# A change to a kernel

A Trainium2 kernel in raw Bass. Each change is traced through the code before it is run; then its result is given, and at the end why.

## The inputs

From the reference program:

~~~python
D_MODEL = 1024
BATCH = 1
SEQ = 256
DEPTH = 2
N_A_LAYERS = DEPTH // 2
N_B_LAYERS = DEPTH - N_A_LAYERS
NSA_HEADS = 16
NSA_HEAD_DIM = D_MODEL // NSA_HEADS
NSA_KV_GROUPS = 2
NSA_HEADS_PER_GROUP = NSA_HEADS // NSA_KV_GROUPS
NSA_KV_WIDTH = NSA_KV_GROUPS * NSA_HEAD_DIM
NSA_GATE_WIDTH = 3 * NSA_HEADS
NSA_IN_WIDTH = D_MODEL + 6 * NSA_KV_WIDTH + NSA_GATE_WIDTH
CMP_BLOCK = 32
CMP_STRIDE = 16
CMP_MLP_HIDDEN = 128
SLC_BLOCK = 64
SLC_TOPK = 16
WINDOW = 512
NSA_Q_BLOCK = 64
FORCE_BONUS = 1000.0
DIFF_HEADS = 8
DIFF_HEAD_DIM = D_MODEL // (2 * DIFF_HEADS)
DIFF_V_DIM = 2 * DIFF_HEAD_DIM
DIFF_Q_BLOCK = 128
ROPE_THETA = 500000.0
ROPE_FRACTION = 4
D_FF = 2816
DEEPNORM_ALPHA = (2 * DEPTH) ** 0.25
DEEPNORM_BETA = (8 * DEPTH) ** -0.25
NORM_EPS = 1e-5
NEG = -1e30
kernel_name = 'yoco_nsa_diffattn_macaron_deepnorm'
~~~

The reference program's inputs, by name, type and shape:

~~~text
x: float32 [1, 256, 1024]
ffn1_w_gate: float32 [2, 1024, 2816]
ffn1_w_up: float32 [2, 1024, 2816]
ffn1_w_down: float32 [2, 2816, 1024]
ffn2_w_gate: float32 [2, 1024, 2816]
ffn2_w_up: float32 [2, 1024, 2816]
ffn2_w_down: float32 [2, 2816, 1024]
ln_g: float32 [2, 3, 1024]
ln_b: float32 [2, 3, 1024]
a_w_in: float32 [1, 1024, 1840]
a_cmp_pos_k: float32 [1, 32, 64]
a_cmp_w1_k: float32 [1, 2048, 128]
a_cmp_b1_k: float32 [1, 128]
a_cmp_w2_k: float32 [1, 128, 64]
a_cmp_pos_v: float32 [1, 32, 64]
a_cmp_w1_v: float32 [1, 2048, 128]
a_cmp_b1_v: float32 [1, 128]
a_cmp_w2_v: float32 [1, 128, 64]
a_w_out: float32 [1, 1024, 1024]
b_w_kv_shared: float32 [1024, 2048]
b_w_q: float32 [1, 1024, 1024]
b_lambda_q1: float32 [1, 64]
b_lambda_k1: float32 [1, 64]
b_lambda_q2: float32 [1, 64]
b_lambda_k2: float32 [1, 64]
b_subln_g: float32 [1, 128]
b_w_out: float32 [1, 1024, 1024]
~~~

## The kernel

This version passes the check below. Parts that the changes do not touch are left out, as marked.

~~~python
from contextlib import ExitStack
import concourse.bass as bass
from concourse import mybir
F32 = mybir.dt.float32
F32R = mybir.dt.float32r
BF16 = mybir.dt.bfloat16
ALU = mybir.AluOpType
ACT = mybir.ActivationFunctionType
AX = mybir.AxisListType
P = 128
SEQ, D, FF, DEPTH = 256, 1024, 2816, 2
TOKS = SEQ // P
KT = D // P
# ... lines 14 to 18 left out
DIFF_HEADS, DIFF_V = 8, 128
ROT = DH // 4
# ... lines 21 to 29 left out
SLOTS = 4
UNIT = 2048
G_FULL = FF // 512
# ... lines 33 to 42 left out
def attention_jobs(heads_per_turn):
    jobs, turns = [], []
    for tok in range(TOKS):
        for share in range(2):
            h0 = share * heads_per_turn
            per_job = 2 - tok
            sets = [list(range(h, h + per_job)) for h in range(h0, h0 + heads_per_turn, per_job)]
            jobs += [(len(turns), tok, heads, heads is sets[-1]) for heads in sets]
            turns.append((tok, share))
    return jobs, turns
# ... lines 53 to 61 stand in the diff
def ends_turn(jobs, j, turn):
    return j >= 0 and jobs[j][3] and jobs[j][0] == turn
def jobs_through(jobs, turn):
    return sum(job[0] <= turn for job in jobs)
def count_events():
    unit, fill, turn = {}, {}, []
# ... lines 68 to 78 left out
    def pair(*name):
        turn.extend([(*name, 0), (*name, 1)])
    def four(*name):
        turn.extend([(*name, part) for part in range(4)])
    pair("x", "start", 0)
    pair("x", "start", 1)
    for stage in STAGES:
# ... lines 86 to 88 left out
        if stage == "nsa_in":
# ... lines 90 to 93 left out
            for i, _, tr, pv in job_steps(NSA_JOBS):
                if i == 0:
                    pair("q", 1)
                if tr:
                    turn.append(("p", "nsa", i - 2))
                if i == 3:
                    turn.append(("pc",))
                for part in LATE_PARTS["nsa"].get(i, ()):
                    turn.append(("qr", "nsa", 1, part))
                if i in TILE0_DONE["nsa"]:
# ... lines 104 to 121 stand in the diff
    return unit, fill, {name: i for i, name in enumerate(turn)}, {
        name: i for i, name in enumerate([t for t in turn if t[0] in "xh"])}
UNIT_OF, FILL_OF, TURN_OF, SPLIT_OF = count_events()
def units_through(stage, g):
# ... lines 126 to 132 left out
def unit_shape(n):
    stage = [s for s in STAGES if UNIT_OF[s] <= n][-1]
    j = n - UNIT_OF[stage]
    if stage.startswith("ffn"):
        return (4, 512) if j < 4 * G_FULL else (8, HALF) if j < UNITS_GU else (2, D)
    if stage in ("nsa_out", "diff_out"):
        return 2, D
    if stage == "nsa_in" and j in (2, 3):
        return 4, KV_COLS - 512
    return 4, 512
def build_program(nc, x_in, const, squares_in, w_gates, w_ups, w_downs, ln_g, ln_b, w_in, w_out_a,
                  cmp_pos, cmp_w1, cmp_b1, cmp_w2, w_kv, w_q, lambdas, subln_g, w_out_b, out):
    with ExitStack() as ctx:
        def sb(name, shape, dt=F32, scope=ctx):
            return scope.enter_context(nc.sbuf_tensor(name, shape, dt))
        def sem(name):
            return ctx.enter_context(nc.semaphore(name))
        raw = sb("raw", [P, SLOTS, UNIT])
        w_hi = sb("w_hi", [P, SLOTS, UNIT], F32R)
        w_lo = sb("w_lo", [P, SLOTS, UNIT], F32R)
        x = sb("x", [P, TOKS, D])
        y = sb("y", [P, TOKS, D])
        xt_hi = sb("xt_hi", [P, KT, SEQ], F32R)
        xt_lo = sb("xt_lo", [P, KT, SEQ], F32R)
# ... lines 157 to 179 left out
        rms = sb("rms", [P, 3, 4, 4])
        late = ExitStack()
        with late:
# ... lines 183 to 189 left out
            with dif:
                dqs = sb("dqs", [P, 2 * DIFF_HEADS, SEQ], F32R, dif)
                dks = sb("dks", [P, 2, 2 * DIFF_HEADS, SEQ], F32R, dif)
        nsa = ExitStack()
# ... lines 194 to 213 left out
        dq = k_nat
# ... lines 215 to 217 left out
        beside = [v[:, a:a + 2 * DH * h].rearrange("p (h s d) -> p h s d", s=2, d=DH) for v, a, h in (
            (flat(nqs), 0, 4), (flat(nqs), 2048, 4), (flat(w1v).bitcast(F32R), 0, 16), (flat(xt_lo), 0, 16),
            (flat(dqs), 0, 16), (flat(dqs), 2048, 16), (flat(y).bitcast(F32R), 0, 16), (flat(xt_lo), 0, 16))]
        rotated = [kv_a[:, tok, KS:KS + 512].rearrange("p (m g d) -> p m g d", m=2, d=DH)[:, :, 0:2, :]
                   for tok in range(TOKS)] + [v[:, tok, :].rearrange("p (h d) -> p h d", d=DH)
                                              for v in (nq, k_nat, dq) for tok in range(TOKS)]
        turned_probs = y[:, 0, :].rearrange("p (a c) -> p a c", a=2)
        branch = [y[:, 1, 0:512], y[:, 1, 512:1024]]
        acc = ctx.enter_context(nc.psum_tensor("acc", [P, 4, 512], F32))
# ... lines 227 to 233 stand in the diff
        small_in = sem("small_in")
        norm_in = sem("norm_in")
        w1_in = sem("w1_in")
        raw_in = [sem(f"raw_in{i}") for i in range(SLOTS)]
        hi_ready = sem("hi_ready")
        lo_ready = sem("lo_ready")
        unit_used = sem("unit_used")
# ... lines 241 to 243 left out
        acc_free = sem("acc_free")
# ... lines 245 to 247 left out
        tr_free = [sem(f"tr_free{bank}") for bank in range(2)]
        beside_hi = sem("beside_hi")
        beside_ready = sem("beside_ready")
# ... lines 251 to 262 left out
        cs_copied = sem("cs_copied")
        cexp_done = sem("cexp_done")
        gate_exp = sem("gate_exp")
        score_full = sem("score_full")
# ... lines 267 to 272 stand in the diff
        lam_sum = sem("lam_sum")
        lam_exp = sem("lam_exp")
        dve_step = sem("dve_step")
        pool_step = sem("pool_step")
        maps_joined = sem("maps_joined")
        rms_ready = sem("rms_ready")
        squares_summed = sem("squares_summed")
# ... lines 280 to 286 left out
        def weights(buf, n):
            k, c = unit_shape(n)
            return buf[:, n % SLOTS, 0:k * c].rearrange("p (k c) -> p k c", k=k)
# ... lines 290 to 293 left out
        def filled(eng, stage, g, tok):
            if tok == 0:
                eng.wait_ge(tile0_full, TILE0_FILLS[stage, g])
            else:
                eng.wait_ge(unit_used, units_through(stage, g))
        block = ctx.enter_context(nc.Block())
        @block.sync
        def _(sp):
            def load_x(tok):
                sp.dma_start(x[:, tok, :], x_in[tok * P:(tok + 1) * P, :]).then_inc(x_landed[tok], 16)
            def load(n, src, freed=None):
                if freed is not None:
                    sp.wait_ge(lo_ready, freed)
                elif n >= SLOTS:
                    sp.wait_ge(lo_ready, n - SLOTS + 1)
                sp.dma_start(weights(raw, n), src).then_inc(raw_in[n % SLOTS], 16)
            def load_ffn(stage):
# ... lines 311 to 313 left out
                def group(g, peeled):
                    for j, (w, half) in enumerate([(wg, 0), (wg, 1), (wu, 0), (wu, 1)]):
                        src = w[half * 512:(half + 1) * 512, bass.ds(g * 512, 512)].rearrange(
                            "(k p) c -> p k c", p=P)
                        if stage == "ffn0" and peeled and j == 3:
                            load_x(1)
                        load(n0 + j, src, None if peeled else g * 4 + (n0 + j - SLOTS + 1))
                        if stage == "ffn0" and peeled and j == 0:
                            sp.dma_start(squares, squares_in).then_inc(squares_landed, 16)
                            load_x(0)
# ... lines 324 to 350 left out
            for half in range(2):
                sp.wait_ge(half_ready, half + 1)
                cols = slice(half * 512, (half + 1) * 512)
                sp.dma_start(out[P:2 * P, cols], x[:, 1, cols]).then_inc(out_done, 16)
            sp.wait_ge(out_done, 16 * 3)
        @block.gpsimd
        def _(pool):
# ... lines 358 to 362 left out
            pool.wait_ge(raw_in[SLOTS - 1], 16)
# ... lines 364 to 389 left out
            def split_unit(n, quarters=range(4)):
                slot, (k, c) = n % SLOTS, unit_shape(n)
                pool.wait_ge(raw_in[slot], 16 * (n // SLOTS + 1))
                pool.wait_ge(unit_used, n - SLOTS + 1)
                for q in quarters:
                    part = slice(q * k * c // 4, (q + 1) * k * c // 4)
                    hi = w_hi[:, slot, part]
                    link(pool.tensor_copy(hi, raw[:, slot, part]))
                    ins = pool.tensor_tensor(w_lo[:, slot, part], raw[:, slot, part], hi.bitcast(F32), ALU.subtract)
                if q == 3:
# ... lines 400 to 405 stand in the diff
            def heads_of(v, tok, c0, heads):
                return v[:, tok, c0:c0 + heads * DH].rearrange("p (h d) -> p h d", d=DH)
            link(pool.memset(half_pow[:], -0.5))
# ... lines 409 to 414 left out
            for tok in range(TOKS):
                pool.wait_ge(acc_free, FILL_OF["nsa_in", 0, tok] + 1)
# ... lines 417 to 425 left out
            for tok in range(TOKS):
                pool.wait_ge(acc_free, FILL_OF["nsa_in", 1, tok] + 1)
# ... lines 428 to 436 left out
            for tok in range(TOKS):
                pool.wait_ge(acc_free, FILL_OF["kv", 0, tok] + 1)
                if tok:
                    pool.wait_ge(rope_done, 5)
# ... lines 441 to 462 stand in the diff
            inverse_root(4)
            load_norm(5)
            inverse_root(5)
        @block.scalar
        def _(act):
            def split_unit(n, slot, in_count, used):
                act.wait_ge(raw_in[slot], in_count)
                if used is not None:
                    act.wait_ge(unit_used, used)
                k, c = unit_shape(n)
                act.activation(w_hi[:, slot, 0:k * c], raw[:, slot, 0:k * c], ACT.Copy).then_inc(hi_ready, 1)
            def split_units(n0, n1):
                for n in range(n0, min(n1, N_UNITS)):
                    split_unit(n, n % SLOTS, 16 * (n // SLOTS + 1), n - SLOTS + 1 if n >= SLOTS else None)
            def high_part(name, dst):
                act.wait_ge(tr_full, TURN_OF[name] + 1)
                act.activation(dst, trb[:, TURN_OF[name] % 2].rearrange("p (k c) -> p k c", c=P), ACT.Copy).then_inc(
                    tr_hi, 1)
            def copy_turned(name, dst):
                t = TURN_OF[name]
                act.wait_ge(tr_full, t + 1)
                act.activation(dst, trb[:, t % 2].rearrange("p (k c) -> p k c", c=P), ACT.Copy).then_inc(
                    tr_free[t % 2], 1)
            def copy_heads(name, tok, part, dst):
                copy_turned((*name, tok, part), dst[:, 4 * part:4 * part + 4, tok * P:(tok + 1) * P])
            def split_beside(k):
                act.wait_ge(rope_done, k + 1)
                dst, src = beside[k][:, :, 0, :], rotated[k]
                if len(src.shape) == 4:
                    for m in range(2):
                        ins = act.activation(dst[:, 2 * m:2 * m + 2], src[:, m], ACT.Copy)
                else:
                    ins = act.activation(dst, src, ACT.Copy)
                ins.then_inc(beside_hi, 1)
            def x_high(of, tok, parts=range(2)):
                for part in parts:
                    high_part(("x", of, tok, part), xt_hi[:, 4 * part:4 * part + 4, tok * P:(tok + 1) * P])
            def ffn_stage(stage, pending):
                n0, e0, t0 = UNIT_OF[stage], FILL_OF[stage, 0, 0], TURN_OF["h", stage, 0, 0]
                pending()
                def silu(tok, c):
                    act.activation(sil[:, tok, 0:c], acc[:, 2 * tok, 0:c], ACT.Silu).then_inc(silu_done, 1)
                def h_high(t, bank, g, tok, k):
                    act.wait_ge(tr_full, t + 1)
                    act.activation(ht_hi[:, bass.ds(4 * g, k), tok * P:(tok + 1) * P],
                                   trb[:, bank, 0:k * P].rearrange("p (k c) -> p k c", c=P),
                                   ACT.Copy).then_inc(tr_hi, 1)
                with act.Fori(0, G_FULL - 1) as g:
                    act.wait_ge(tile0_full, g + TILE0_FILLS[stage, 0])
                    silu(0, 512)
                    for j in range(4):
                        n = n0 + 4 + j
                        if j == 3:
                            act.wait_ge(unit_used, 4 * g + (n0 + 4))
# ... lines 517 to 538 left out
            def exps(kind, jobs, i, base):
                _, tok, heads, _ = jobs[i]
                width = P * (tok + 1)
                bank = diff_bank[i] if kind == "diff" else score_bank[i % 3]
# ... lines 543 to 546 left out
                for h in heads:
                    for m in range(2):
                        s = bank[:, k * width:(k + 1) * width]
                        p = s if kind == "diff" and m else probs[:, i % 3, k * width:(k + 1) * width]
                        ins = act.activation(p, s, ACT.Exp,
                                             bias=neg_max[:, i % 3, k:k + 1],
                                             accum_out=sums[:, tok, m, h:h + 1])
                        k += 1
                ins.then_inc(exp_done, 1)
            def copy_p(kind, j):
                copy_turned(("p", kind, j), turned_probs[:, j % 2].rearrange("p (k c) -> p k c", c=P))
            def copy_joined(j):
                t = TURN_OF["p", "diff", j]
# ... lines 560 to 581 stand in the diff
            ffn_stage("ffn0", lambda: x_high("start", 1))
            n0 = UNIT_OF["nsa_in"]
            x_high("ffn0", 1)
            split_units(n0 + 4, n0 + 8)
            for k in range(2):
                split_beside(k)
# ... lines 588 to 597 left out
            act.wait_ge(acc_free, FILL_OF["nsa_in", 0, 1] + 1)
# ... lines 599 to 613 left out
                    exps("nsa", NSA_JOBS, i, 0)
# ... lines 615 to 628 left out
            split_units(n0 + 4, n0 + 12)
            ffn_stage("ffn2", lambda: None)
            n0 = UNIT_OF["diff_q"]
            x_high("ffn2", 1)
            for k in range(4, 6):
                split_beside(k)
# ... lines 635 to 665 stand in the diff
            split_units(n0 + 6, n0 + 8)
            ffn_stage("ffn3", lambda: x_high("diff_out", 1))
        @block.vector
        def _(dve):
# ... lines 670 to 674 left out
            def split_unit(n, slot, ready):
                dve.wait_ge(hi_ready, ready)
                k, c = unit_shape(n)
                dve.tensor_tensor(w_lo[:, slot, 0:k * c], raw[:, slot, 0:k * c],
                                  w_hi[:, slot, 0:k * c].bitcast(F32), ALU.subtract).then_inc(lo_ready, 1)
            def split_units(n0, n1):
                for n in range(n0, min(n1, N_UNITS)):
                    split_unit(n, n % SLOTS, n + 1)
            def low_part(name, hi, lo):
                t = TURN_OF[name]
                dve.wait_ge(tr_hi, SPLIT_OF[name] + 1)
                dve.tensor_tensor(lo, trb[:, t % 2].rearrange("p (k c) -> p k c", c=P), hi.bitcast(F32),
                                  ALU.subtract).then_inc(tr_free[t % 2], 1)
            def x_low(of, tok, parts=range(2)):
                for part in parts:
                    at = slice(4 * part, 4 * part + 4), slice(tok * P, (tok + 1) * P)
                    low_part(("x", of, tok, part), xt_hi[:, at[0], at[1]], xt_lo[:, at[0], at[1]])
            def split_beside(k):
                dve.wait_ge(beside_hi, k + 1)
                hi, lo, src = beside[k][:, :, 0, :], beside[k][:, :, 1, :], rotated[k]
                if len(src.shape) == 4:
                    for m in range(2):
                        ins = dve.tensor_tensor(lo[:, 2 * m:2 * m + 2], src[:, m],
                                                hi[:, 2 * m:2 * m + 2].bitcast(F32), ALU.subtract)
                else:
                    ins = dve.tensor_tensor(lo, src, hi.bitcast(F32), ALU.subtract)
                ins.then_inc(beside_ready, 1)
# ... lines 702 to 705 left out
            def norm(stage, tok):
                k = NORM_OF[stage]
                group = G_FULL + 1 if stage.startswith("ffn") else 0
                e = FILL_OF[stage, group, tok]
                filled(dve, stage, group, tok)
                dve.scalar_tensor_tensor(y[:, tok, :], x[:, tok, :], ALPHA,
                                         acc[:, 2 * tok:2 * tok + 2].rearrange("p a c -> p (a c)"),
                                         ALU.mult, ALU.add).then_inc(acc_free, 1)
                dve.wait_ge(acc_free, e + 1)
# ... lines 715 to 725 left out
            def ffn_stage(stage, pending):
# ... lines 727 to 730 left out
                def gated(i, tok, c):
                    dve.wait_ge(silu_done, i + 1)
                    dve.scalar_tensor_tensor(h_nat[:, tok, 0:c], sil[:, tok, 0:c], 0.5, acc[:, 2 * tok + 1, 0:c],
                                             ALU.mult, ALU.mult).then_inc(acc_free, 1)
                def h_low(s, bank, g, tok, k):
                    dve.wait_ge(tr_hi, s + 1)
                    dve.tensor_tensor(ht_lo[:, bass.ds(4 * g, k), tok * P:(tok + 1) * P],
                                      trb[:, bank, 0:k * P].rearrange("p (k c) -> p k c", c=P),
                                      ht_hi[:, bass.ds(4 * g, k), tok * P:(tok + 1) * P].bitcast(F32),
                                      ALU.subtract).then_inc(tr_free[bank], 1)
# ... lines 741 to 804 left out
            def maxima(jobs, i, base, bank):
                _, tok, heads, _ = jobs[i]
# ... lines 807 to 847 left out
            def queries_out(tok):
                filled(dve, "nsa_in", 1, tok)
                dve.tensor_scalar(nq[:, tok, :], acc[:, 2 * tok:2 * tok + 2].rearrange("p a c -> p (a c)"),
                                  DH ** -0.5, None, ALU.mult).then_inc(acc_free, 1)
# ... lines 852 to 879 left out
            def compressed_shift(tok):
# ... lines 881 to 885 left out
                dve.tensor_tensor(cs[:, tok], cs[:, tok], bc(cmax[:, tok, :].unsqueeze(2), P, NSA_HEADS, 16),
                                  ALU.subtract).then_inc(cs_shifted, 1)
# ... lines 888 to 893 left out
            def nsa_mix(turn):
                tok, g = NSA_TURNS[turn]
                h0 = g * 8
                heads = slice(h0, h0 + 8)
                dve.wait_ge(exp_done, jobs_through(NSA_JOBS, turn))
# ... lines 899 to 904 left out
                parts = [(aux[:, 1], csum[:, tok, heads]), (acc[:, 2], share[:, 0, 0:8]), (acc[:, 3], share[:, 1, 0:8])]
                for j, (to, (bank, f)) in enumerate(zip(dst, parts)):
                    if j == 0:
                        dve.wait_ge(cmp_out, turn + 1)
                    if j == 1:
                        dve.wait_ge(turn_full, turn + 1)
# ... lines 911 to 915 left out
                dve.tensor_tensor(o, o, dst[2], ALU.add).then_inc(turn_mixed, 1)
# ... lines 917 to 938 left out
            for tok in range(TOKS):
                filled(dve, "kv", 0, tok)
                dve.tensor_copy(k_nat[:, tok, :], acc[:, 2 * tok:2 * tok + 2].rearrange("p a c -> p (a c)")).then_inc(
                    acc_free, 1)
                split_units(n0 + 4 + 2 * tok, n0 + 6 + 2 * tok)
            for tok in range(TOKS):
                filled(dve, "kv", 1, tok)
                dve.tensor_copy(v_b[:, tok, :], acc[:, 2 * tok:2 * tok + 2].rearrange("p a c -> p (a c)")).then_inc(
# ... lines 947 to 955 left out
            def diff_queries_out(tok):
                filled(dve, "diff_q", 0, tok)
                dve.wait_ge(beside_ready, 5 + tok)
                dve.tensor_scalar(dq[:, tok, :], acc[:, 2 * tok:2 * tok + 2].rearrange("p a c -> p (a c)"),
                                  DH ** -0.5, None, ALU.mult).then_inc(acc_free, 1)
            diff_queries_out(0)
            dve.wait_ge(lam_exp, 1)
            link(dve.tensor_tensor(lam[:, 2:3], lam[:, 1:2], lam[:, 0:1], ALU.subtract))
            dve.tensor_scalar(lam[:, 3:4], lam[:, 2:3], LAMBDA_INIT, None, ALU.subtract)
# ... lines 965 to 996 stand in the diff
                hs = slice(heads[0], heads[-1] + 1)
                dve.wait_ge(exp_done, len(NSA_JOBS) + i + 1)
                link(dve.reciprocal(share[:, 1, hs], sums[:, tok, 1, hs]))
                link(dve.scalar_tensor_tensor(share[:, 0, hs], sums[:, tok, 0, hs], lam[:, 3:4], share[:, 1, hs],
                                              ALU.mult, ALU.mult))
                for k, h in enumerate(heads):
                    first = probs[:, i % 3, 2 * k * width:(2 * k + 1) * width]
                    second = diff_bank[i][:, (2 * k + 1) * width:(2 * k + 2) * width]
                    ins = dve.scalar_tensor_tensor(first, second, share[:, 0, h:h + 1], first, ALU.mult, ALU.add)
                ins.then_inc(maps_joined, 1)
            def diff_sums(turn):
# ... lines 1008 to 1014 stand in the diff
                tok, g = DIFF_TURNS[turn]
                o, to = acc[:, 2 + turn % 2], dq[:, tok, g * 512:(g + 1) * 512]
                dve.wait_ge(rms_pow, turn + 1)
                for k in range(4):
                    at = slice(k * DIFF_V, (k + 1) * DIFF_V)
                    ins = dve.scalar_tensor_tensor(to[:, at], o[:, at], rms[:, 2, turn, k:k + 1], sub_g[:], ALU.mult,
# ... lines 1021 to 1044 stand in the diff
        def _(pe):
            def three(out_ap, s_hi, s_lo, hi, lo, first, last):
                pe.matmul(out_ap, s_hi, hi, start=first, stop=False)
                pe.matmul(out_ap, s_hi, lo, start=False, stop=False)
                return pe.matmul(out_ap, s_lo, hi, start=False, stop=last)
            def columns_unit(n, j, tok, inner=None):
                hi, lo = weights(w_hi, n), weights(w_lo, n)
                cols = hi.shape[2]
                for k in range(4):
                    if inner and k in inner:
                        inner[k]()
                    kt = 4 * (j % 2) + k
# ... lines 1057 to 1066 left out
            def rows_unit(s_hi, s_lo, tiles):
                def emit(n, j, tok, halves=range(2)):
                    hi, lo = weights(w_hi, n), weights(w_lo, n)
                    for k in range(2):
                        kt = 2 * j + k
                        sh, sl = (s[:, kt, tok * P:(tok + 1) * P] for s in (s_hi, s_lo))
                        for c in halves:
                            cols = slice(c * 512, (c + 1) * 512)
                            ins = three(acc[:, 2 * tok + c], sh, sl, hi[:, k, cols], lo[:, k, cols], kt == 0,
                                        kt == tiles - 1)
                    return ins
                return emit
            def run_units(tok, n0, js, emit, ready=None, between=None, inner=None):
                for pos, j in enumerate(js):
# ... lines 1081 to 1083 left out
                    if tok == 0:
                        pe.wait_ge(lo_ready, n + 1 if ready is None else ready + pos)
                    ins = emit(n, j, tok, inner[pos]) if inner and pos in inner else emit(n, j, tok)
                    if tok == 1:
                        ins.then_inc(unit_used, 1)
                return ins
            def turn_blocks(t, bank, blocks, wait):
                if wait is not None:
                    pe.wait_ge(tr_free[bank], wait)
# ... lines 1093 to 1098 left out
            def turn_wide(name, src, parts=range(2)):
                for part in parts:
                    turn((*name, part), [src[:, (4 * part + j) * P:(4 * part + j + 1) * P] for j in range(4)])
            def turn_x(stage, tok):
                pe.wait_ge(x_ready, 2 * NORM_OF[stage] + tok + 1)
                turn_wide(("x", stage, tok), x[:, tok, :])
            def copied(*name):
                t = TURN_OF[name]
                pe.wait_ge(tr_free[t % 2], t // 2 + 1)
            def open_acc(e):
                if e >= 2:
                    pe.wait_ge(acc_free, e - 1)
# ... lines 1111 to 1113 left out
            def group(tok, e, n0, js, emit, between=None, operand=None, inner=None):
                open_acc(e)
                if operand is not None:
                    for part in range(2):
                        copied(*operand, part)
                finish(tok, run_units(tok, n0, js, emit, between=between, inner=inner))
            def ffn_stage(stage, turn_rest, operand, next_x):
                n0, e0, t0 = UNIT_OF[stage], FILL_OF[stage, 0, 0], TURN_OF["h", stage, 0, 0]
                def turn_h(g, tok, k):
                    pe.wait_ge(acc_free, 2 * g + (e0 + tok + 1))
# ... lines 1124 to 1128 left out
                with pe.Fori(0, G_FULL - 1) as g:
                    pe.wait_ge(acc_free, 2 * g + e0)
# ... lines 1131 to 1133 left out
                    pe.wait_ge(acc_free, 2 * g + (e0 + 1))
# ... lines 1135 to 1148 left out
                for i, js in enumerate(DOWN_GROUPS):
# ... lines 1150 to 1159 left out
                    if stage == "ffn3" and i == len(DOWN_GROUPS) - 1:
                        for half in range(2):
                            for j in js:
                                ins = emit(n0 + UNITS_GU + j, j, 1, [half])
                                if half:
                                    ins.then_inc(unit_used, 1)
# ... lines 1166 to 1181 left out
            def scores(jobs, i, bank, q_t, key_t):
                _, tok, heads, _ = jobs[i]
# ... lines 1184 to 1197 left out
            def values(kind, jobs, j, v_of, width, first, per_turn):
                turn_no, tok, heads, last = jobs[j]
# ... lines 1200 to 1229 left out
            def turn_kr(m):
                pe.wait_ge(beside_ready, 2)
# ... lines 1232 to 1255 left out
            def turn_q(tok):
                pe.wait_ge(acc_free, FILL_OF["nsa_in", 1, tok] + 1)
                turn_wide(("q", tok), nq[:, tok, :])
            def turn_heads(name, tok, part, k):
                pe.wait_ge(beside_ready, k + 1)
                turn((*name, tok, part), [beside[k][:, 4 * part + j].rearrange("p s d -> p (s d)").bitcast(F32)
                                          for j in range(4)])
# ... lines 1263 to 1283 left out
            def nsa_first(turn_no):
                tok, g = NSA_TURNS[turn_no]
                if turn_no:
                    pe.wait_ge(turn_read, turn_no)
# ... lines 1288 to 1293 left out
            pe.wait_ge(acc_free, e + 3)
            for i, sc, tr, pv in job_steps(NSA_JOBS):
# ... lines 1296 to 1304 left out
                if sc:
                    if i >= 3:
                        pe.wait_ge(exp_done, i - 2)
# ... lines 1308 to 1324 left out
                if i in TILE0_DONE["nsa"]:
                    half = TILE0_DONE["nsa"].index(i)
                    pe.wait_ge(turn_mixed, half + 1)
# ... lines 1328 to 1332 left out
            group(1, e + 1, n0, range(4), columns_unit, None, ("x", "ffn1", 1))
            group(0, e + 2, n0 + 4, range(4), columns_unit)
            group(1, e + 3, n0 + 4, range(4), columns_unit)
            ffn_stage("ffn2", lambda: None, ("x", "ffn1"), True)
            n0, e = UNIT_OF["diff_q"], FILL_OF["diff_q", 0, 0]
            def swap_keys(parts):
# ... lines 1339 to 1358 stand in the diff
                for h in heads:
                    for kb in range(tok + 1):
                        ins = pe.matmul(acc[:, 2 + turn_no % 2, (h % 4) * DIFF_V:(h % 4 + 1) * DIFF_V],
# ... lines 1362 to 1374 stand in the diff
                for c in range(2):
                    cols = slice(c * 512, (c + 1) * 512)
                    ins = three(acc[:, c], xt_hi[:, kt, 0:P], xt_lo[:, kt, 0:P], weights(w_hi, n)[:, kt % 2, cols],
                                weights(w_lo, n)[:, kt % 2, cols], kt == 0, kt == KT - 1)
# ... lines 1379 to 1399 stand in the diff
                    pe.wait_ge(maps_joined, i - 1)
# ... lines 1401 to 1421 stand in the diff
    c = np.zeros((P, C_COLS), np.float32)
    q = np.arange(P)
    squares = np.concatenate([np.eye(P), np.where(q[None, :] <= q[:, None], 0.0, NEG)], 1).astype(np.float32)
    half = ROT // 2
    inv = np.float32(500000.0) ** (-np.arange(half, dtype=np.float32) * np.float32(2.0) / np.float32(ROT))
    ang = np.arange(SEQ, dtype=np.float32)[:, None] * inv[None, :].astype(np.float32)
    for tok in range(TOKS):
# ... lines 1429 to 1475 left out
~~~

## The check

Each version is built for the chip and then run in the instruction-level simulator with its race detector on. The run must end, and the outputs must be finite and agree with the reference within bounds. A version can fail by a data race, a semaphore race, a deadlock, NaN or inf, wrong values, a read of memory that it has not written, or a refusal by the build. The simulator fills memory that was never written with NaN and refuses most reads of bytes that still belong to an earlier tile.

## Change 1, to the kernel above

~~~diff
--- before.py
+++ after.py
@@ -53,9 +53,14 @@
 NSA_JOBS, NSA_TURNS = attention_jobs(NSA_HEADS // 2)
 DIFF_JOBS, DIFF_TURNS = attention_jobs(DIFF_HEADS // 2)
 TILE0_DONE = {"nsa": (14, 15), "diff": (7, 9)}
-DIFF_NORM_STEP = {0: 6, 1: 8, 2: 12}
-DIFF_OUT_STEPS = {10: (0,), 11: (1,), 12: (2, 3), 13: (4,)}
-LATE_PARTS = {"nsa": {6: (0,), 9: (1,), 11: (2,), 13: (3,)}, "diff": {2: (0,), 3: (2,), 4: (1,), 5: (3,)}}
+LATE_PARTS = {"nsa": {6: (0,), 9: (1,), 11: (2,), 13: (3,)}, "diff": {3: (0,), 4: (1,), 5: (3,)}}
+DIFF_BANKS = [0, 1, 2, 3, 0, 1, 2, 3, 0, 2, 3, 2]
+DIFF_KEY_PARTS = {0: (0, 1), 1: (2, 3)}
+DIFF_LATE_END = {3: (2,)}
+DIFF_SUMS = {5: 0, 7: 1, 11: 2}
+DIFF_NORMS = {6: 0, 8: 1, 12: 2}
+DIFF_OUT_STEPS = {10: (0,), 11: (1, 2), 12: (3, 4), 13: (5, 6)}
+DIFF_TILE1_HALF = 13
 def job_steps(jobs):
     for i in range(len(jobs) + 3):
         yield i, i < len(jobs), 0 <= i - 2 < len(jobs), i - 3
@@ -104,18 +109,24 @@
                     turn.append(("x", "nsa_o", 0, TILE0_DONE["nsa"].index(i)))
             pair("x", "nsa_o", 1)
         if stage == "diff_q":
-            for name in ("kr", "ks"):
-                for tok in range(TOKS):
-                    four(name, "diff", tok)
+            four("kr", "diff", 0)
+            four("kr", "diff", 1)
+            four("ks", "diff", 0)
             four("qr", "diff", 0)
             for i, _, tr, pv in job_steps(DIFF_JOBS):
+                for part in DIFF_KEY_PARTS.get(i, ()):
+                    turn.append(("ks", "diff", 1, part))
+                for part in LATE_PARTS["diff"].get(i, ()):
+                    turn.append(("qr", "diff", 1, part))
                 if tr:
                     turn.append(("p", "diff", i - 2))
-                for part in LATE_PARTS["diff"].get(i, ()):
+                for part in DIFF_LATE_END.get(i, ()):
                     turn.append(("qr", "diff", 1, part))
                 if i in TILE0_DONE["diff"]:
                     turn.append(("x", "diff_o", 0, TILE0_DONE["diff"].index(i)))
-            pair("x", "diff_o", 1)
+                if i == DIFF_TILE1_HALF:
+                    turn.append(("x", "diff_o", 1, 0))
+            turn.append(("x", "diff_o", 1, 1))
         if stage in NORM_OF and stage != "ffn3":
             for tok in range(TOKS):
                 pair("x", stage, tok)
@@ -227,7 +238,7 @@
         trb = ctx.enter_context(nc.psum_tensor("trb", [P, 2, 512], F32))
         aux = ctx.enter_context(nc.psum_tensor("aux", [P, 2, 512], F32))
         score_bank = [acc[:, 0], acc[:, 1], aux[:, 0]]
-        diff_bank = [score_bank[i % 3] for i in range(9)] + [aux[:, 1], aux[:, 0], aux[:, 1]]
+        diff_bank = [(acc[:, 0], acc[:, 1], aux[:, 0], aux[:, 1])[b] for b in DIFF_BANKS]
         const_in = sem("const_in")
         squares_landed = sem("squares_landed")
         x_landed = [sem(f"x_landed{tok}") for tok in range(TOKS)]
@@ -267,6 +278,7 @@
         max_ready = sem("max_ready")
         exp_done = sem("exp_done")
         turn_full = sem("turn_full")
+        values_full = sem("values_full")
         cmp_out = sem("cmp_out")
         turn_read = sem("turn_read")
         turn_mixed = sem("turn_mixed")
@@ -400,6 +412,15 @@
                     ins.then_inc(lo_ready, 1)
                     pool.wait_ge(lo_ready, n + 1)
                     pool.sem_inc(hi_ready, 1)
+            def split_low(n, quarters):
+                slot, (k, c) = n % SLOTS, unit_shape(n)
+                pool.wait_ge(hi_ready, n + 1)
+                for q in quarters:
+                    part = slice(q * k * c // 4, (q + 1) * k * c // 4)
+                    ins = pool.tensor_tensor(w_lo[:, slot, part], raw[:, slot, part],
+                                             w_hi[:, slot, part].bitcast(F32), ALU.subtract)
+                if q == 3:
+                    ins.then_inc(lo_ready, 1)
             def split_units(n0, n1):
                 for n in range(n0, n1):
                     split_unit(n)
@@ -441,22 +462,25 @@
                 rotate(heads_of(k_nat, tok, 0, 16), tok, 16).then_inc(rope_done, 1)
             load_norm(3)
             inverse_root(3)
-            for tok in range(TOKS):
+            def rotate_queries(tok):
                 pool.wait_ge(acc_free, FILL_OF["diff_q", 0, tok] + 1)
                 if tok:
                     pool.wait_ge(rope_done, 7)
                 rotate(heads_of(dq, tok, 0, 16), tok, 16).then_inc(rope_done, 1)
-            n = UNIT_OF["diff_out"] + 2
             def diff_root(k):
                 pool.wait_ge(rms_ready, k + 1)
                 pool.tensor_tensor(rms[:, 2, k, :], rms[:, 1, k, :], half_pow[:], ALU.pow).then_inc(rms_pow, 1)
-            pool.wait_ge(beside_ready, 8)
-            pool.wait_ge(lo_ready, n)
-            split_unit(n)
+            n = UNIT_OF["diff_out"]
+            rotate_queries(0)
+            split_low(n, range(4))
+            split_low(n + 1, range(2))
+            rotate_queries(1)
+            split_low(n + 1, range(2, 4))
+            split_unit(n + 2)
             diff_root(0)
-            split_unit(n + 1, range(2))
+            split_unit(n + 3, range(2))
             diff_root(1)
-            split_unit(n + 1, range(2, 4))
+            split_unit(n + 3, range(2, 4))
             diff_root(2)
             diff_root(3)
             load_norm(4)
@@ -560,22 +584,14 @@
                 act.wait_ge(tr_full, t + 1)
                 act.activation(turned_probs[:, j % 2, 0:2 * P], trb[:, t % 2, 0:2 * P], ACT.Copy).then_inc(
                     tr_free[t % 2], 1)
-            def squares_of(turn):
-                act.wait_ge(turn_full, len(NSA_TURNS) + turn + 1)
-                for k in range(4):
-                    ins = act.activation(branch[0][:, k * DIFF_V:(k + 1) * DIFF_V],
-                                         acc[:, 2 + turn % 2, k * DIFF_V:(k + 1) * DIFF_V], ACT.Square,
-                                         accum_out=rms[:, 0, turn, k:k + 1])
+            def squares_of(j):
+                turn_no, tok, heads, _ = DIFF_JOBS[j]
+                act.wait_ge(values_full, j + 1)
+                for h in heads:
+                    at = slice((h % 4) * DIFF_V, (h % 4 + 1) * DIFF_V)
+                    ins = act.activation(branch[0][:, at], acc[:, 2 + turn_no % 2, at], ACT.Square,
+                                         accum_out=rms[:, 0, turn_no, h % 4:h % 4 + 1])
                 ins.then_inc(squares_summed, 1)
-            def split_parts(n, parts):
-                slot, (k, c) = n % SLOTS, unit_shape(n)
-                act.wait_ge(raw_in[slot], 16 * (n // SLOTS + 1))
-                act.wait_ge(unit_used, n - SLOTS + 1)
-                for q in parts:
-                    part = slice(q * k * c // 4, (q + 1) * k * c // 4)
-                    ins = act.activation(w_hi[:, slot, part], raw[:, slot, part], ACT.Copy)
-                if q == 3:
-                    ins.then_inc(hi_ready, 1)
             split_units(0, 1)
             x_high("start", 0)
             split_units(1, 4)
@@ -635,31 +651,34 @@
             act.wait_ge(lam_sum, 1)
             act.activation(lam[:, 0:2], lam[:, 0:2], ACT.Exp).then_inc(lam_exp, 1)
             split_units(n0 + 4, n0 + 5)
-            for part in (0, 2):
-                copy_heads(("kr", "diff"), 0, part, dks[:, 0])
+            copy_heads(("kr", "diff"), 0, 0, dks[:, 0])
+            copy_heads(("kr", "diff"), 0, 2, dks[:, 0])
+            copy_heads(("kr", "diff"), 1, 0, dks[:, 0])
             split_beside(6)
-            for part in (0, 2):
-                copy_heads(("kr", "diff"), 1, part, dks[:, 0])
-                split_parts(n0 + 5, (part, part + 1))
-            for tok in range(TOKS):
-                for part in (0, 2):
-                    copy_heads(("ks", "diff"), tok, part, dks[:, 1])
-            for part in (0, 2):
-                copy_heads(("qr", "diff"), 0, part, dqs)
-            split_beside(7)
+            copy_heads(("kr", "diff"), 1, 2, dks[:, 0])
+            split_units(n0 + 5, n0 + 6)
+            copy_heads(("ks", "diff"), 0, 0, dks[:, 1])
+            copy_heads(("ks", "diff"), 0, 2, dks[:, 1])
+            copy_heads(("qr", "diff"), 0, 0, dqs)
+            copy_heads(("qr", "diff"), 0, 2, dqs)
             for i, sc, tr, pv in job_steps(DIFF_JOBS):
+                for part in DIFF_KEY_PARTS.get(i, ())[0:1]:
+                    copy_heads(("ks", "diff"), 1, part, dks[:, 1])
+                if i == 2:
+                    split_beside(7)
                 if sc:
                     exps("diff", DIFF_JOBS, i, len(NSA_JOBS))
                 if tr:
                     copy_joined(i - 2)
-                if i > 3:
-                    for part in LATE_PARTS["diff"].get(i, ()):
-                        copy_heads(("qr", "diff"), 1, part, dqs)
-                if pv >= 0 and DIFF_JOBS[pv][3]:
-                    squares_of(DIFF_JOBS[pv][0])
+                for part in DIFF_LATE_END.get(i, ()):
+                    copy_heads(("qr", "diff"), 1, part, dqs)
+                if pv >= 0:
+                    squares_of(pv)
                 if i in TILE0_DONE["diff"]:
                     x_high("diff_o", 0, [TILE0_DONE["diff"].index(i)])
-            x_high("diff_o", 1)
+                if i == DIFF_TILE1_HALF:
+                    x_high("diff_o", 1, [0])
+            x_high("diff_o", 1, [1])
             n0 = UNIT_OF["diff_out"]
             split_units(n0 + 4, n0 + 6)
             x_high("diff_out", 0)
@@ -965,32 +984,16 @@
             dve.tensor_scalar(sub_g[:], sub_g[:], 1.0 - LAMBDA_INIT, None, ALU.mult)
             def copy_heads(name, tok, part, dst):
                 copy_turned((name, "diff", tok, part), dst[:, 4 * part:4 * part + 4, tok * P:(tok + 1) * P])
-            def split_parts(n, parts):
-                slot, (k, c) = n % SLOTS, unit_shape(n)
-                dve.wait_ge(hi_ready, n + 1)
-                for q in parts:
-                    part = slice(q * k * c // 4, (q + 1) * k * c // 4)
-                    ins = dve.tensor_tensor(w_lo[:, slot, part], raw[:, slot, part], w_hi[:, slot, part].bitcast(F32),
-                                            ALU.subtract)
-                if q == 3:
-                    ins.then_inc(lo_ready, 1)
-            split_parts(n0 + 4, (0, 1))
             copy_heads("kr", 0, 1, dks[:, 0])
-            split_parts(n0 + 4, (2, 3))
             copy_heads("kr", 0, 3, dks[:, 0])
+            copy_heads("kr", 1, 1, dks[:, 0])
             split_beside(6)
-            copy_heads("kr", 1, 1, dks[:, 0])
             copy_heads("kr", 1, 3, dks[:, 0])
-            split_parts(n0 + 5, (0,))
             copy_heads("ks", 0, 1, dks[:, 1])
-            split_parts(n0 + 5, (1,))
             copy_heads("ks", 0, 3, dks[:, 1])
-            copy_heads("ks", 1, 1, dks[:, 1])
-            copy_heads("ks", 1, 3, dks[:, 1])
+            copy_heads("qr", 0, 1, dqs)
             diff_queries_out(1)
-            for part in (1, 3):
-                copy_heads("qr", 0, part, dqs)
-            split_parts(n0 + 5, (2, 3))
+            copy_heads("qr", 0, 3, dqs)
             def join_maps(i):
                 _, tok, heads, _ = DIFF_JOBS[i]
                 width = P * (tok + 1)
@@ -1008,7 +1011,7 @@
                 tok, g = DIFF_TURNS[turn]
                 first_sums = sums[:, tok, 0, 4 * g:4 * g + 4]
                 link(dve.scalar_tensor_tensor(rms[:, 1, turn, :], first_sums, EPS, first_sums, ALU.mult, ALU.mult))
-                dve.wait_ge(squares_summed, turn + 1)
+                dve.wait_ge(squares_summed, jobs_through(DIFF_JOBS, turn))
                 dve.scalar_tensor_tensor(rms[:, 1, turn, :], rms[:, 0, turn, :], 1.0 / DIFF_V, rms[:, 1, turn, :],
                                          ALU.mult, ALU.add).then_inc(rms_ready, 1)
             def diff_norm(turn):
@@ -1021,24 +1024,27 @@
                                                    ALU.mult)
                 ins.then_inc(turn_mixed, 1)
             for i, sc, tr, pv in job_steps(DIFF_JOBS):
+                if i in DIFF_NORMS:
+                    diff_norm(DIFF_NORMS[i])
                 if sc:
                     maxima(DIFF_JOBS, i, len(NSA_JOBS), diff_bank[i])
-                if i == 0:
-                    split_beside(7)
+                for part in DIFF_KEY_PARTS.get(i, ())[1:2]:
+                    copy_heads("ks", 1, part, dks[:, 1])
+                for part in LATE_PARTS["diff"].get(i, ()):
+                    copy_heads("qr", 1, part, dqs)
                 if i and i - 1 < len(DIFF_JOBS):
                     join_maps(i - 1)
-                if i <= 3:
-                    for part in LATE_PARTS["diff"].get(i, ()):
-                        copy_heads("qr", 1, part, dqs)
-                for turn in range(len(DIFF_TURNS) - 1):
-                    if i == DIFF_NORM_STEP[turn]:
-                        diff_norm(turn)
-                if pv >= 0 and DIFF_JOBS[pv][3]:
-                    diff_sums(DIFF_JOBS[pv][0])
+                if i == 2:
+                    split_beside(7)
+                if i in DIFF_SUMS:
+                    diff_sums(DIFF_SUMS[i])
                 if i in TILE0_DONE["diff"]:
                     x_low("diff_o", 0, [TILE0_DONE["diff"].index(i)])
+                if i == DIFF_TILE1_HALF:
+                    x_low("diff_o", 1, [0])
+            diff_sums(len(DIFF_TURNS) - 1)
             diff_norm(len(DIFF_TURNS) - 1)
-            x_low("diff_o", 1)
+            x_low("diff_o", 1, [1])
             out_stage("diff_out")
             ffn_stage("ffn3", lambda: x_low("diff_out", 1))
         @block.tensor
@@ -1339,20 +1345,23 @@
                 for tok, part in parts:
                     swap_halves(("ks", "diff", tok, part), ("kr", "diff", tok, part),
                                 dks[:, 0, 4 * part:4 * part + 4, tok * P:(tok + 1) * P])
-            parts = [(tok, part) for tok in range(TOKS) for part in range(4)]
             group(0, e, n0, range(4), columns_unit,
                   {3: lambda: turn_x("ffn2", 1)}, ("x", "ffn2", 0))
             group(1, e + 1, n0, range(4), columns_unit, None, ("x", "ffn2", 1), inner={
                 1: {k: lambda k=k: turn_heads(("kr", "diff"), 0, k, 4) for k in range(4)},
                 2: {k: lambda k=k: turn_heads(("kr", "diff"), 1, k, 5) for k in range(4)},
-                3: {k: lambda k=k: swap_keys(parts[2 * k:2 * k + 2]) for k in range(4)}})
-            for part in range(4):
+                3: {0: lambda: swap_keys([(0, 0), (0, 1)]), 1: lambda: swap_keys([(0, 2), (0, 3)]),
+                    2: lambda: turn_heads(("qr", "diff"), 0, 0, 6),
+                    3: lambda: turn_heads(("qr", "diff"), 0, 1, 6)}})
+            for part in range(2, 4):
                 turn_heads(("qr", "diff"), 0, part, 6)
             def diff_values(j):
                 turn_no, tok, heads, last = DIFF_JOBS[j]
                 if j == 0:
                     pe.wait_ge(acc_free, e + 1)
-                elif DIFF_JOBS[j - 1][3] and turn_no >= 2:
+                elif not DIFF_JOBS[j - 1][3]:
+                    pe.wait_ge(squares_summed, j)
+                elif turn_no >= 2:
                     pe.wait_ge(turn_mixed, len(NSA_TURNS) + turn_no - 1)
                 copied("p", "diff", j)
                 k = 0
@@ -1362,13 +1371,13 @@
                                         turned_probs[:, j % 2, k * P:(k + 1) * P],
                                         v_b[:, kb, h * DIFF_V:(h + 1) * DIFF_V], start=(kb == 0), stop=(kb == tok))
                         k += 1
-                if last:
-                    ins.then_inc(turn_full, 1)
+                ins.then_inc(values_full, 1)
+            def last_job(bank, before=len(DIFF_JOBS)):
+                return max(i for i in range(before) if DIFF_BANKS[i] == bank)
             def diff_out_piece(kt):
                 n = UNIT_OF["diff_out"] + kt // 2
                 if kt == 0:
-                    pe.wait_ge(exp_done, len(NSA_JOBS) + 8)
-                    pe.wait_ge(maps_joined, 8)
+                    pe.wait_ge(maps_joined, last_job(0) + 1)
                 if kt % 4 == 0:
                     copied("x", "diff_o", 0, kt // 4)
                 pe.wait_ge(lo_ready, n + 1)
@@ -1379,21 +1388,27 @@
                 if kt == KT - 1:
                     finish(0, ins)
             for i, sc, tr, pv in job_steps(DIFF_JOBS):
+                if i == 0:
+                    pe.wait_ge(acc_free, e)
+                    for part in range(4):
+                        copied("ks", "diff", 0, part)
+                if i == 4:
+                    for part in range(4):
+                        copied("ks", "diff", 1, part)
                 if i in (0, 2):
                     for m in range(2):
                         copied("qr", "diff", 0, 2 * m + i // 2)
                 if i in (4, 8):
                     for m in range(2):
                         copied("qr", "diff", 1, 2 * m + i // 8)
-                if i == 0:
-                    pe.wait_ge(acc_free, e)
-                    for tok, part in parts:
-                        copied("ks", "diff", tok, part)
                 if sc:
-                    if i >= 3:
-                        pe.wait_ge(maps_joined, i - 1 - (i < 10))
+                    if DIFF_BANKS[i] in DIFF_BANKS[:i]:
+                        pe.wait_ge(maps_joined, last_job(DIFF_BANKS[i], i) + 1)
                     scores(DIFF_JOBS, i, diff_bank[i], lambda h, m: dqs[:, 8 * m + h],
                            lambda h, m, part: dks[:, part, 8 * m + h])
+                swap_keys([(1, part) for part in DIFF_KEY_PARTS.get(i, ())])
+                for part in LATE_PARTS["diff"].get(i, ()):
+                    turn_heads(("qr", "diff"), 1, part, 7)
                 for kt in DIFF_OUT_STEPS.get(i, ()):
                     diff_out_piece(kt)
                 if tr:
@@ -1401,21 +1416,40 @@
                     _, tok, heads, _ = DIFF_JOBS[i - 2]
                     turn(("p", "diff", i - 2), [probs[:, (i - 2) % 3, j * P:(j + 1) * P]
                                                 for j in ((0, 1) if tok else (0, 2))])
-                for part in LATE_PARTS["diff"].get(i, ()):
-                    turn_heads(("qr", "diff"), 1, part, 7)
                 if pv >= 0:
                     diff_values(pv)
+                for part in DIFF_LATE_END.get(i, ()):
+                    turn_heads(("qr", "diff"), 1, part, 7)
                 if i in TILE0_DONE["diff"]:
                     half = TILE0_DONE["diff"].index(i)
                     pe.wait_ge(turn_mixed, len(NSA_TURNS) + half + 1)
                     turn_wide(("x", "diff_o", 0), dq[:, 0, :], [half])
-            for kt in (5, 6):
-                diff_out_piece(kt)
+                if i == DIFF_TILE1_HALF:
+                    pe.wait_ge(turn_mixed, len(NSA_TURNS) + 3)
+                    turn_wide(("x", "diff_o", 1), dq[:, 1, :], [0])
+            diff_out_piece(7)
+            n0 = UNIT_OF["diff_out"]
+            open_acc(FILL_OF["diff_out", 0, 1])
+            def tile1_pieces(kts, half):
+                cols = slice(half * 512, (half + 1) * 512)
+                for kt in kts:
+                    n = n0 + kt // 2
+                    ins = three(acc[:, 2 + half], xt_hi[:, kt, P:2 * P], xt_lo[:, kt, P:2 * P],
+                                weights(w_hi, n)[:, kt % 2, cols], weights(w_lo, n)[:, kt % 2, cols], kt == 0,
+                                kt == KT - 1)
+                    if half and kt % 2:
+                        ins.then_inc(unit_used, 1)
+            copied("x", "diff_o", 1, 0)
+            tile1_pieces(range(4), 0)
             pe.wait_ge(turn_mixed, len(NSA_TURNS) + len(DIFF_TURNS))
-            turn_wide(("x", "diff_o", 1), dq[:, 1, :])
-            diff_out_piece(7)
-            group(1, FILL_OF["diff_out", 0, 1], UNIT_OF["diff_out"], range(4), rows_unit(xt_hi, xt_lo, KT),
-                  {3: lambda: turn_x("diff_out", 0)}, ("x", "diff_o", 1))
+            turn_wide(("x", "diff_o", 1), dq[:, 1, :], [1])
+            tile1_pieces(range(4), 1)
+            copied("x", "diff_o", 1, 1)
+            for j in (2, 3):
+                if j == 3:
+                    turn_x("diff_out", 0)
+                for half in range(2):
+                    tile1_pieces((2 * j, 2 * j + 1), half)
             ffn_stage("ffn3", lambda: turn_x("diff_out", 1), ("x", "diff_out"), False)
 def constants():
     import numpy as np
~~~

### Trace

1. Hunks in order.
 - Tables: new bank, key, sum, norm and output-step tables, with qr parts rescheduled.
 - `count_events`: new order of ks, qr, p, x turns.
 - `diff_bank`: four banks, acc 0, acc 1, aux 0, aux 1.
 - New semaphore `values_full`.
 - Pool: `split_low`; query rotation interleaved with weight splits of units n to n+3; waits on `beside_ready` 8 and `lo_ready` n dropped.
 - ACT: squares per job, `split_parts` gone, copies reordered.
 - DVE: low parts of two units gone; sums and norms moved.
 - PE: qr turns inside the group, new bank waits, tile 1 output in halves through `tile1_pieces`.

2. Jobs by hand. Tile 0 gives jobs 0,1 (turn 0) and 2,3 (turn 1), two heads each. Tile 1 gives 4..7 (turn 2) and 8..11 (turn 3), one head each. Steps run i=0..14.

3. Does PE issue turns in `TURN_OF` order? PE: kr0, kr1, ks0, qr0 parts 0,1 in unit 3, then 2,3. i=0: ks1 parts 0,1; i=1: parts 2,3; i=2: p0; i=3: qr1/0, p1, qr1/2; i=4: qr1/1, p2; i=5: qr1/3, p3; i=7: p5, x0/0; i=9: p7, x0/1; i=13: p11, x1/0; then x1/1. The table lists the same. The total is still 8+8+8+12+4, so later bank parities stay.

4. Is each turn copied exactly once? ACT takes kr, ks and qr0 parts 0,2, and qr1/2 via `DIFF_LATE_END`. DVE takes the odd parts and qr1/0, 1, 3 via `LATE_PARTS`. ks1: `[0:1]` gives ACT 0 and 2, `[1:2]` gives DVE 1 and 3. Increments of one `tr_free` bank by two engines are separated, because turn t+2 waits for the release of turn t.

5. Cycle inside diff_q group 1? ACT splits n0+5 before ks0/0 and needs `unit_used` n0+2, which PE posts after unit 1. qr0/0 in unit 3 needs `beside_ready` 7: ACT's `split_beside(6)` after kr1/0, `rope_done` 7 from `rotate_queries(0)`, and `acc_free` from `diff_queries_out(0)`. qr0/1 needs ks0/3, which DVE copies before `diff_queries_out(1)`. No member waits for the group's end.

6. Pool splits. With n=n0+4, `split_low(n)` waits `hi_ready` n+1, posted by ACT after its `unit_used` wait; that also protects w_lo's slot. Could Pool's `lo_ready` increment overtake DVE's for diff_q? Rotation 0 waits `acc_free`, released after DVE saw all four units used, so no. Unit n+1 increments only at q=3. `split_unit(n+2)` follows the wait for `hi_ready` n+2, so Pool's `sem_inc` follows ACT's increments. SP overwrites raw of n only at `lo_ready` n+1, after both reads. The Trainium skill warns that Pool instructions do not order its cores; each core's quarter reads only its own partitions, and the final increment needs all cores, each in order.

7. Does dropping `beside_ready` 8 free an overwrite? The units occupy raw, w_hi and w_lo, while beside[7] is xt_lo. Both are guarded by their own waits. `rotate_queries(1)` follows `split_low(n+1, range(2))`, whose hi part ACT finishes before the loop; `rope_done` 8 is therefore reachable at i=2.

8. Storage aliases. beside[4], beside[5] are dqs; copying qr0 there follows `tr_full` of later turns, hence after kr was read. beside[6] is all of y; `turned_probs` is first written for p0, behind all qr0 turns. beside[7] is xt_lo: writing waits on `rope_done` 8, behind the complete tile-1 group; x_low at i=7 follows the last qr1 turn at i=5. dq tile 1 is overwritten by norm 2 at i=12, long after both splits at i=2.

9. Acc 2 at `diff_values(0)`: the explicit wait is only `acc_free` e+1, while the tile-1 drain gives e+2. Is that a race now that qr0/1 is copied before the drain? The i=2 scores wait for qr0/3, copied by DVE after `diff_queries_out(1)`; values start at i=3. `exp_done` and `maps_joined` lie behind the same DVE queue point. Closed. For acc 0 at i=0, wait e looks low too, but qr0 turns required `beside_ready` 7, behind tile 0's drain.

10. Score banks. i=0..3 use four distinct banks. Reuse: i=4 waits `maps_joined` 1, i=5 2, i=6 3, i=7 4, i=8 5, i=9 (bank 2, last 6) 7, i=10 (bank 3, last 7) 8, i=11 (bank 2, last 9) 10. Join follows `exp_done`, so maxima, exps and join are all past. DVE joins 9 at i=10, before PE's i=11 needs it. probs slot i%3: ACT's exps(i) follows `copy_joined(i-3)`, whose turn PE made after the join. neg_max is reused after join i-2, which saw exp_done i-1.

11. Operands of scores. Job 0 needs q parts 0,2 and job 2 parts 1,3; awaited. Tile 1 waits for all ks1 at i=4, qr1 parts 0,2 at 4 and 1,3 at 8; ks turns need kr copied. Keys of tile 0 suffice before i=4.

12. Values and squares share a bank. Non-first job j waits `squares_summed` j, so ACT has left the bank. Job 1 at PE i=4 needs ACT's squares_of(0) at i=3, fed by values 0 at i=3. Job 4 (acc 2) waits norm 0; job 8 (acc 3) at i=11 waits norm 1 of DVE i=8. Each then_inc sits on the job's last matmul; matmuls complete in program order. `start` clears bits, not finished heads' data.

13. Sums and norms. DVE i=5 waits squares 2 (ACT i=4); i=7 waits 4 (ACT i=6); i=11 waits 8 (ACT i=10); the last waits 12. Pool's diff_root(0) follows split n+2, and diff_root(1) half of n+3, which needs only `unit_used` n0+4. Norm 2 at i=12 precedes maps_joined 12, but depends on PE work only up to the i=11 scores. PE's x turn at i=13 waits norm 2. No cycle.

14. Tile 0 output. Piece 0 at i=10 writes acc 0 and 1; `last_job(0)`=8 gives `maps_joined` 9, also past job 5, the last on bank 1. Jobs 9 to 11 use aux. Pieces 0,1,2,...,6 then 7 cover K in order; units are awaited by `lo_ready`.

15. Tile 1 output. Half 0 writes acc 2 after PE waited turn_mixed for norm 2; half 1 writes acc 3 after the wait for all norms. Each bank starts at kt 0 and stops at kt 7. `unit_used` rises at kt 1, 3, 5, 7 of half 1: four, each after half 0 used that unit, and after tile 0's piece 7. Is a missing `finish(1, ...)` fatal? Its body is left out, but `filled` for tile 1 waits on `unit_used` alone, and the ffn3 tail increments that way.

16. `turn_x("diff_out", 0)` before unit 3: ACT's next splits need `unit_used` n0+1 and n0+2, both posted already; DVE's tile-0 norm needs piece 7. ACT's `hi_ready` increment there follows x1/1, behind diff_root(3), thus behind Pool's last one. No cycle or mixed increment.

17. Nothing reached a failure. The riskiest new access is the values write into acc 2 with the early wait, closed by `copied("qr", "diff", 0, 2 * m + i // 2)` at i=2; next comes the acc 3 output write, closed by the full `turn_mixed` wait. The forecast is a pass, with residual doubt in left-out bodies such as `finish` and `maxima`.

Verdict before the run: it passes the check (chance of passing: 85 in 100).

### Result

The version passed the check.

## Why change 1 passed

A near version failed with a data race:

~~~text
PsumBankConflict: PSUM bank conflict (core 0): PE WRITE(acc) and the earlier Activation READ(acc) both use PSUM bank 2, partitions 0-31, and nothing orders them: the earlier instruction is Activation instruction #365 and engine PE is only synchronized with Activation instructions through #363.
Prior Instruction I-1436 : ACT Activation out=[dt.float32@y_set+1152:[[2048, 128], [1, 128]], dt.float32@rms_set+1:[[48, 128], [1, 1]]] in=[dt.float32@acc_set+1152:[[2048, 128], [1, 128]], 0, 1, 0] func=ActivationFunctionType.Square  update:S[squares_summed]++1
[cut]
~~~

From that version to this one:

~~~diff
--- before.py
+++ after.py
@@ -1360,5 +1360,7 @@
                 if j == 0:
                     pe.wait_ge(acc_free, e + 1)
-                elif DIFF_JOBS[j - 1][3] and turn_no >= 2:
+                elif not DIFF_JOBS[j - 1][3]:
+                    pe.wait_ge(squares_summed, j)
+                elif turn_no >= 2:
                     pe.wait_ge(turn_mixed, len(NSA_TURNS) + turn_no - 1)
                 copied("p", "diff", j)
~~~

The weakest place is `diff_values`. `squares_of(j)` now reads the accumulator bank after every job, while PE writes the next heads of the same turn into other columns of that same bank. In the kernel before the change, `squares_of` waited on `turn_full`, which only a turn's last job raised, so no write of that turn was left to collide.

The line that keeps it right is `pe.wait_ge(squares_summed, j)` under `elif not DIFF_JOBS[j - 1][3]:`. The last Square of each job raises the count, so j means jobs 0 to j-1 are read.

The near version lacks exactly this branch. Its message fits job 0: `acc_set+1152` is bank 2, column 128, and `rms_set+1` is turn 0, second head. The conflicting PE write is likely job 1's, whose heads 2 and 3 go into that bank; the message does not name its instruction. There `copied("p", "diff", j)` orders PE only behind an earlier ACT copy.

The deciding rule is in the message and in the Trainium skill's PSUM page: a TensorE write and a ScalarE access to one bank and quadrant must be ordered, disjoint columns included. Turn changes are covered by alternating banks and, from turn 2, by `turn_mixed`.

On a chip. No chip run of this version is shown, and a pass in the simulator leaves that open.

The trace in hindsight. The forecast was right. Step 12 decided it: "Non-first job j waits `squares_summed` j, so ACT has left the bank".

Step 6 is false in "released after DVE saw all four units used". For tile 0, `filled` waits on `tile0_full`; `unit_used` rises only at tile 1. Its conclusion stands, since PE waits `lo_ready` for each unit before finishing tile 0.

Step 17 named acc 2's early wait as riskiest; the near run shows the hazard was step 12's.

Step 15 leaned on the left-out `finish`; the pass settles that doubt, and the one about `maxima`, for the simulator only. The bank waits 1, 2, 3, 4, 5, 7, 8, 10, the 40 turns and the four `unit_used` increments recount correctly.

To carry over. When a ScalarE read of a PSUM bank moves from once per turn to once per job, check that each later matmul into that bank waits for the previous read, even where the columns are disjoint.
